# A change to a kernel

A Trainium2 kernel in raw Bass. Each change is traced through the code before it is run; then its result is given, and at the end why.

## The inputs

From the reference program:

~~~python
D_MODEL = 1024
BATCH = 1
SEQ = 256
DEPTH = 2
GRID_W = 64
HEAD_DIM = 64
EPS = 1e-6
ROPE_THETA = 10000.0
Q_BLOCK = 128
NEG_INF = -1e30
NA_HEADS = 4
NA_WIN_ROWS = 8
NA_WIN_COLS = 16
GQA_Q_HEADS = 6
GQA_KV_HEADS = 2
DIL_GROUPS = ((128, 1), (512, 4), (2048, 16))
DIL_HEADS_PER_GROUP = 2
DIL_HEADS = len(DIL_GROUPS) * DIL_HEADS_PER_GROUP
QA_W = NA_HEADS * HEAD_DIM
QB_W = GQA_Q_HEADS * HEAD_DIM
QC_W = DIL_HEADS * HEAD_DIM
KA_W = NA_HEADS * HEAD_DIM
KB_W = GQA_KV_HEADS * HEAD_DIM
KC_W = DIL_HEADS * HEAD_DIM
Q_W = QA_W + QB_W + QC_W
KV_W = KA_W + KB_W + KC_W
N_BRANCHES = 3
GATE_W = N_BRANCHES * D_MODEL
IN_W = Q_W + 2 * KV_W + GATE_W
BR_A = NA_HEADS * HEAD_DIM
BR_B = GQA_Q_HEADS * HEAD_DIM
BR_C = DIL_HEADS_PER_GROUP * HEAD_DIM
BRANCH_W = BR_A + BR_B + BR_C
FFN_DIM = 2816
N_EXPERTS = 8
TOP_K = 2
EXPERT_DIM = 3584
kernel_name = 'hybrid_gated_mixer_encoder'
_drawn_inputs = setup_inputs
def setup_inputs(seed: int = 0) -> dict:
    key = jax.random.key(seed)
    ks = jax.random.split(key, 12)
    n_dense = (DEPTH + 1) // 2
    n_moe = DEPTH // 2
    f32 = jnp.float32
    nrm = jax.random.normal
    x = nrm(ks[0], (BATCH, SEQ, D_MODEL), f32)
    norm_gains = 1.0 + 0.1 * nrm(ks[1], (DEPTH, 2, D_MODEL), f32)
    w_in = nrm(ks[2], (DEPTH, D_MODEL, IN_W), f32) * D_MODEL ** -0.5
    qk_gains = 1.0 + 0.1 * nrm(ks[3], (DEPTH, 3, 2, HEAD_DIM), f32)
    na_rpb = 0.1 * nrm(ks[4], (DEPTH, NA_HEADS, 2 * NA_WIN_ROWS - 1, 2 * NA_WIN_COLS - 1), f32)
    branch_scale = jnp.concatenate([
        jnp.full((BR_A,), BR_A ** -0.5, f32),
        jnp.full((BR_B,), BR_B ** -0.5, f32),
        jnp.full((BR_C,), BR_C ** -0.5, f32)])
    w_branch = nrm(ks[5], (DEPTH, BRANCH_W, D_MODEL), f32) * branch_scale[None, :, None]
    w_out = nrm(ks[6], (DEPTH, D_MODEL, D_MODEL), f32) * D_MODEL ** -0.5
    ffn_w_gu = nrm(ks[7], (n_dense, D_MODEL, 2 * FFN_DIM), f32) * D_MODEL ** -0.5
    ffn_w_down = nrm(ks[8], (n_dense, FFN_DIM, D_MODEL), f32) * FFN_DIM ** -0.5
    moe_router = nrm(ks[9], (n_moe, D_MODEL, N_EXPERTS), f32) * D_MODEL ** -0.5
    moe_w_gu = nrm(ks[10], (n_moe, N_EXPERTS, D_MODEL, 2 * EXPERT_DIM), f32) * D_MODEL ** -0.5
    moe_w_down = nrm(ks[11], (n_moe, N_EXPERTS, EXPERT_DIM, D_MODEL), f32) * EXPERT_DIM ** -0.5
    return {'x': x, 'norm_gains': norm_gains, 'w_in': w_in, 'qk_gains': qk_gains,
            'na_rpb': na_rpb, 'w_branch': w_branch, 'w_out': w_out,
            'ffn_w_gu': ffn_w_gu, 'ffn_w_down': ffn_w_down, 'moe_router': moe_router,
            'moe_w_gu': moe_w_gu, 'moe_w_down': moe_w_down}
def setup_inputs(seed=0):
    import zlib
    import numpy as np
    out = dict(_drawn_inputs(seed))
    spreads = {}
    factors = {}
    for name, (base, spread) in spreads.items():
        noise = np.random.default_rng([zlib.crc32(name.encode()), seed]).standard_normal(out[name].shape)
        drawn = base * np.exp(spread * noise) if base else spread * noise
        out[name] = __import__('jax').numpy.asarray(drawn.astype(out[name].dtype))
    for name, factor in factors.items():
        out[name] = (out[name] * factor).astype(out[name].dtype)
    return out
~~~

## The kernel

This version passes the check below. Parts that the changes do not touch are left out, as marked.

~~~python
from contextlib import ExitStack
import numpy as np
import concourse.bass as bass
from concourse import mybir
F32 = mybir.dt.float32
F32R = mybir.dt.float32r
I32 = mybir.dt.int32
ALU = mybir.AluOpType
ACT = mybir.ActivationFunctionType
AX_X = mybir.AxisListType.X
P = 128
SEQ, D_MODEL, DEPTH = 256, 1024, 2
BLOCKS = SEQ // P
DC = D_MODEL // P
HEAD = 64
GRID_W = 64
GRID_ROWS = SEQ // GRID_W
EPS = 1e-6
SCALE = HEAD ** -0.5
NEG = -1e30
NA_HEADS, NA_WIN_ROWS, NA_WIN_COLS = 4, 8, 16
RPB_ROWS, RPB_COLS = 2 * NA_WIN_ROWS - 1, 2 * NA_WIN_COLS - 1
GQA_Q, GQA_KV = 6, 2
GQA_REP = GQA_Q // GQA_KV
DIL_GROUPS = ((128, 1), (512, 4), (2048, 16))
DIL_PER_GROUP = 2
DIL_HEADS = len(DIL_GROUPS) * DIL_PER_GROUP
Q_HEADS = NA_HEADS + GQA_Q + DIL_HEADS
K_HEADS = NA_HEADS + GQA_KV + DIL_HEADS
QK_HEADS = Q_HEADS + K_HEADS
Q_W, KV_W = Q_HEADS * HEAD, K_HEADS * HEAD
QK_W = Q_W + KV_W
QKV_W = Q_W + 2 * KV_W
GATE_W = 3 * D_MODEL
BRANCH_W = (NA_HEADS + GQA_Q + DIL_PER_GROUP) * HEAD
OC = BRANCH_W // P
FFN = 2816
EXPERTS, EXPERT_DIM = 8, 3584
SLOTS = 96
CAPS = (96, 64, 96, 96, 96, 96, 96, 64)
ROUNDS = 1 + -(-(SEQ - min(CAPS)) // SLOTS)
TILE = 2048
COLS = 512
QKV_TILES = 2 * QKV_W // COLS
GATE_TILES = GATE_W // 256
BRANCH_TILES = D_MODEL // 256
OUT_TILES = DC // 2
FFN_COLS = 256
FFN_STEPS = FFN // FFN_COLS
DENSE_RING = 6
HI_RING = 3
TOKENS = 32
TOKEN_GROUPS = SLOTS // TOKENS
GROUPS = [cap // TOKENS for cap in CAPS]
SMALL = [p for p in range(EXPERTS) if CAPS[p] < SLOTS]
UNWRITTEN = [p for p in SMALL if p < EXPERTS - 1]
Y_ZEROED = 16 * (1 + len(UNWRITTEN))
STREAMS = 4
PARTS = 2
Y_STREAM = D_MODEL // STREAMS
STREAM = (COLS, EXPERT_DIM // STREAMS - COLS)
ACT_COL = (0, STREAM[0])
CHUNKS = [STREAMS * width // P for width in STREAM]
PART_COL = (0, STREAMS * STREAM[0])
MOE_RING = 16
SCATTER_BANKS = ((3, 4, 5, 2), (6, 7, 0, 1))
SINGLES = 4
C_IDENT = 0
C_TRI = C_IDENT + P
C_ONES = C_TRI + P
C_IOTA = C_ONES + P
C_IOTA8 = C_IOTA + SLOTS
C_SPARE = C_IOTA8 + EXPERTS
C_BAND = C_SPARE + 2 * BLOCKS
C_MOD4 = C_BAND + BLOCKS * SEQ
C_MOD16 = C_MOD4 + 4
C_COLM = C_MOD16 + 16
C_ROPE = C_COLM + GRID_W
C_ZERO = C_ROPE + 2 * 2 * BLOCKS * HEAD
C_END = C_ZERO + D_MODEL
ROWS = SLOTS
NO_ROW = EXPERTS * ROWS
NO_Y = NO_ROW - ROWS
# ... lines 84 to 99 left out
UNITS = softmax_units()
NU = len(UNITS)
NV = NU // 2
DUOS = [(v, g) for v in range(NV) for g in range(len(UNITS[2 * v][0]))]
ND_DUOS = len(DUOS)
NS = 2 * ND_DUOS
MASKED = 2 * len([v for v, _ in DUOS if UNITS[2 * v][3] != "B"])
QKT_PAIRS = QK_HEADS // 4
QKT_BANKS = (6, 7, 2, 3)
Q_PAIRS = Q_HEADS // 4
QKT_DVE = [g for g in range(Q_PAIRS, QKT_PAIRS) if (g - Q_PAIRS) % 2 == 0]
QKT_ACT = [g for g in range(QKT_PAIRS) if g not in QKT_DVE]
HEAD_TILES = -(-QK_HEADS // 8)
GATE_PAIRS = GATE_W // (2 * P)
EARLY_PAIRS = 2
GATE_CHUNKS = [6, 4] + [2] * (NV + 1 - 2)
GATE_AT = [range(2 * EARLY_PAIRS + sum(GATE_CHUNKS[:v]), 2 * EARLY_PAIRS + sum(GATE_CHUNKS[:v + 1])) for v in range(NV + 1)]
def dense_tiles():
    tiles = []
    for layer in range(DEPTH):
# ... lines 120 to 133 left out
def down_tiles():
    tiles = [(0, c, 2) for c in range(0, CHUNKS[0], 2)]
    tiles += [(1, c, 1) for c in range(SINGLES)]
    return tiles + [(1, c, 2) for c in range(SINGLES, CHUNKS[1], 2)]
DOWN = down_tiles()
def y_order(groups):
    return (2, 0, 1) if groups == TOKEN_GROUPS else (0, 1)
def moe_tiles():
    tiles = []
    for part in range(PARTS):
        for kind in "gu":
            tiles += [(kind, part, c) for c in range(DC)]
    return tiles + [("d", t, 0) for t in range(len(DOWN))]
DENSE = dense_tiles()
MOE = moe_tiles()
ND = len(DENSE)
PLACE = {t: n for n, t in enumerate(DENSE)}
WIDTH = [OC * 256 if kind == "branch" else TILE for kind, _, _ in DENSE]
MOE_TILES = len(MOE)
MOE_PLACE = {t: j for j, t in enumerate(MOE)}
def build(nc, x_in, norm_gains, w_in, qk_gains, na_rpb, w_branch, w_out, ffn_w_gu, ffn_w_down,
          moe_router, moe_w_gu, moe_w_down, constants, out):
    assert GATE_AT[-1].stop == 2 * GATE_PAIRS
    assert ND % HI_RING == 0 and MOE_TILES % MOE_RING == 0
    attn_slots = (C_ZERO - C_BAND + BLOCKS * KV_W + QK_HEADS // 2 * SEQ + BLOCKS * NA_HEADS * SEQ + 6 * SEQ
                  + 8 * BLOCKS * HEAD) // TILE
    before_merge = DENSE_RING - 2
# ... lines 161 to 165 left out
    with ExitStack() as ctx:
        def sb(name, cols, dt=F32, scope=ctx):
            return scope.enter_context(nc.sbuf_tensor(name, [P, cols], dt))
        def sb_split(name, cols):
            with ExitStack() as scope:
                raw = sb(name, cols, F32, scope)
            return raw, sb(name + "_lo", cols, F32R)
        def sem(name):
            return ctx.enter_context(nc.semaphore(name))
        bank = [ctx.enter_context(nc.psum_tensor(f"bank{i}", [P, 512], F32)) for i in range(8)]
        w_hi_raw, w_hi = sb_split("w_hi", HI_RING * TILE)
        slots = [sb_split(f"w_slot{i}", TILE) for i in range(DENSE_RING)]
        (a_raw, a_hi), (a2_raw, a_lo) = sb_split("a", DC * SEQ), sb_split("a2", DC * SEQ)
        (b_raw, b_hi), (b2_raw, b_lo) = sb_split("b", DC * SEQ), sb_split("b2", DC * SEQ)
        x_sb = sb("x_sb", BLOCKS * D_MODEL)
        h_sb = sb("h_sb", BLOCKS * D_MODEL)
        cst = sb("cst", C_BAND)
        qk_gain = sb("qk_gain", 6 * HEAD)
# ... lines 184 to 203 left out
        picked_rows = nc.dram_tensor("picked_rows", (NO_ROW + 2 * SEQ, D_MODEL), F32).ap()
        y_rows = nc.dram_tensor("y_rows", (NO_Y + 1, D_MODEL), F32).ap()
        with ExitStack() as early:
            attn_cst = sb("attn_cst", C_ZERO - C_BAND, F32, early)
            v_area = sb("v_area", BLOCKS * KV_W, F32, early)
            qkT_area = sb("qkT_area", QK_HEADS // 2 * SEQ, F32, early)
            bias_sb = sb("bias_sb", BLOCKS * NA_HEADS * SEQ, F32, early)
            probT_rope = sb("probT_rope", 6 * SEQ + 4 * 2 * BLOCKS * HEAD, F32, early)
            gate_area = sb("gate_area", 3 * DC * SEQ, F32, early)
            soft_area = sb("soft_area", 2 * BLOCKS * 3 * SEQ, F32, early)
        slots += [sb_split(f"w_slot{i}", TILE) for i in range(DENSE_RING, MOE_RING - 2)]
        late = sb("late", D_MODEL)
        (y_raw, y_hi), y_lo = sb_split("y", TOKEN_GROUPS * Y_STREAM), sb("y_lo_part", TOKEN_GROUPS * Y_STREAM, F32R)
        placeT = sb("placeT", TOKEN_GROUPS * SEQ, F32R)
        raw_slot = [raw[:, :] for raw, _ in slots] + [w_hi_raw[:, s * TILE:(s + 1) * TILE] for s in range(2)]
        lo_slot = [lo[:, :] for _, lo in slots]
        hi_slot = [w_hi[:, s * TILE:(s + 1) * TILE] for s in range(HI_RING)]
        v_sb = v_area[:, :].rearrange("p (b n) -> p b n", b=BLOCKS)
        gatesT = gate_area[:, :].rearrange("p (i t) -> p i t", t=SEQ)
        qk_sb = gate_area[:, 3 * DC * SEQ - BLOCKS * QK_W:].rearrange("p (b n) -> p b n", b=BLOCKS)
        x = x_sb[:, :].rearrange("p (b n) -> p b n", b=BLOCKS)
        h = h_sb[:, :].rearrange("p (b n) -> p b n", b=BLOCKS)
        def pair(hi, lo, n, inner):
            return [v[:, 0:n].rearrange("p (c t) -> p c t", t=inner) for v in (hi, lo)]
        hT = [pair(a_hi, a_lo, DC * SEQ, SEQ), pair(b_hi, b_lo, DC * SEQ, SEQ)]
        oT = pair(b_hi, b_lo, OC * SEQ, SEQ)
        mergedT = pair(a_hi, a_lo, DC * SEQ, SEQ)
        ffn_actT = [v.rearrange("p (s j) t -> p s j t", s=2) for v in pair(a_hi, a_lo, 4 * SEQ, SEQ)]
        picked = a_raw[0:SLOTS, 0:D_MODEL]
        pickedT = a_raw[:, D_MODEL:D_MODEL + DC * SLOTS].rearrange("p (c t) -> p c t", t=SLOTS)
        came = [a_raw[:, 0:D_MODEL], w_hi_raw[:, 2 * TILE:2 * TILE + D_MODEL], w_hi_raw[:, 2 * TILE + D_MODEL:], late[:, :]]
        actT = [v[:, 0:TOKEN_GROUPS * width].rearrange("p (b c t) -> p b c t", b=TOKEN_GROUPS, t=TOKENS)
                for v, width in zip((b_raw, a2_raw), STREAM)]
        act_width = sum(STREAM)
        act_rows = [a2_raw[:, TILE - act_width:], b2_raw[:, 0:act_width], b2_raw[:, act_width:2 * act_width]]
        qkT = qkT_area[:, :].rearrange("p (c t) -> p c t", t=SEQ)
        bias = bias_sb[:, :].rearrange("p (b h k) -> p b h k", b=BLOCKS, h=NA_HEADS)
        score_area, prob_area = [soft_area[:, i * 6 * SEQ:(i + 1) * 6 * SEQ] for i in range(2)]
        square = [score_area[:, i * COLS:(i + 1) * COLS] for i in range(2)]
        gate_y = [a[:, 0:2 * SEQ].rearrange("p (b t) -> p b t", b=2) for a in (score_area, prob_area)]
        gate_yc = [a[:, 2 * SEQ:3 * SEQ] for a in (score_area, prob_area)]
        gate_yab = [a[:, 3 * SEQ:4 * SEQ] for a in (score_area, prob_area)]
        gate_sum = [a[:, 4 * SEQ:5 * SEQ] for a in (score_area, prob_area)]
        rope_a, rope_b = prob_area, probT_rope[:, 0:6 * SEQ]
        probT = probT_rope[:, 0:8 * SEQ].rearrange("p (s e c t) -> p s e c t", s=2, e=2, c=2)
        tab = probT_rope[:, 6 * SEQ:].rearrange("p (k s b d) -> p k s b d", k=4, s=2, b=BLOCKS)
        qkg = qk_gain[:, :].rearrange("p (a b d) -> p a b d", a=3, b=2)
        gains = gainT[:, :].rearrange("p (k c) -> p k c", c=DC)
        router, *router_parts = [v[:, :].rearrange("p (c e) -> p c e", c=DC) for v in (router_sb, router_hi, router_lo)]
        ss = head_ss[:, :].rearrange("p (b h) -> p b h", b=BLOCKS)
# ... lines 254 to 259 left out
        ones = cst[:, C_ONES:C_ONES + P]
        iota = cst[:, C_IOTA:C_IOTA + SLOTS]
        spare_row = cst[:, C_SPARE:C_BAND]
        iota8 = cst[:, C_IOTA8:C_IOTA8 + EXPERTS]
# ... lines 264 to 266 left out
        colmask = attn_cst[:, C_COLM - C_BAND:C_ROPE - C_BAND]
        rope_cs = attn_cst[:, C_ROPE - C_BAND:C_ZERO - C_BAND].rearrange("p (r s b d) -> p r s b d", r=2, s=2, b=BLOCKS)
        ffn_act = [score_area[:, i * 512:(i + 1) * 512] for i in range(2)]
        at = [TOKEN_GROUPS * STREAM[0]]
        def cut(n):
            at[0] += n
            return b_raw[:, at[0] - n:at[0]]
        gain_row = late[:, :]
        choose = cut(BLOCKS * SLOTS).rearrange("p (b t) -> p b t", b=BLOCKS)
        logitsT = cut(SEQ)[0:EXPERTS, :]
        gate_now = cut(BLOCKS)
        def route_tile(i):
            return route[:, i * BLOCKS * EXPERTS:(i + 1) * BLOCKS * EXPERTS].rearrange("p (b e) -> p b e", b=BLOCKS)
# ... lines 280 to 292 left out
        def pick_tile(i):
            return pick[:, i * BLOCKS:(i + 1) * BLOCKS]
# ... lines 295 to 329 left out
        last_y_done, last_y_copied = sem("last_y_done"), sem("last_y_copied")
        rows_zeroed, ranks_ready, dispatched, picked_loaded = (
            sem("rows_zeroed"), sem("ranks_ready"), sem("dispatched"), sem("picked_loaded"))
        banks_read = sem("banks_read")
        placeT_done, placeT_ready = sem("placeT_done"), sem("placeT_ready")
# ... lines 335 to 341 left out
        OVER = ROUNDS > 1
        def used(layer, kind, i):
            return PLACE[(kind, layer, i)] + 1
        def moe_used(item, j):
            return item * MOE_TILES + (ND + j + 1)
        def ffn_bank(s, g):
            return bank[g] if s == 0 else bank[4 + 2 * (s % 2) + g]
        def score_bank(d, e):
            return bank[2 * (d % 2) + e] if DUOS[d][0] == 0 else bank[e]
        def pv_bank(v):
            return bank[3 - v % 2]
        def branch_banks(m):
            return (bank[4], bank[5]) if m % 2 else (bank[6], bank[7])
        def soft(u):
            v, e = divmod(u, 2)
            n = len(UNITS[u][0]) * SEQ
            base = e * BLOCKS * n if v == 0 else v % 3 * 4 * SEQ + e * BLOCKS * n
            return soft_area[:, base:base + BLOCKS * n].rearrange("p (b k) -> p b k", b=BLOCKS)
        def tiles_of(v):
            return [(g, e) for g in range(len(UNITS[2 * v][0])) for e in range(2)]
        def first_tile(v):
            return 2 * DUOS.index((v, 0))
        def probT_of(v, g, e):
            return probT[:, (g if v == 0 else v) % 2, e]
        def prob_bank(v, k):
            return bank[(6, 7, 2)[k % 3]] if v == 0 else bank[6 + k]
        def o_place(u):
            col = UNITS[u][2]
            return slice(col % P, col % P + HEAD), col // P
        def by_expert(rows):
            return rows[0:rows.shape[0] // ROWS * ROWS, :].rearrange("(e t) n -> e t n", t=ROWS)
        def landed(item, j):
            return item * (16 * MOE_TILES // MOE_RING) + 16 * (dense_loads[moe_slot(j)] + j // MOE_RING + 1)
        def act_cols(b, part):
            return act_rows[b][:, ACT_COL[part]:ACT_COL[part] + STREAM[part]]
        def y_place(b):
            return bank[(6, 7, 2)[b]][:, 0:Y_STREAM]
        def units(item, first):
            if first:
                return PARTS * sum(GROUPS[:item])
            return item * (PARTS * TOKEN_GROUPS) - PARTS * (EXPERTS * TOKEN_GROUPS - sum(GROUPS))
        def y_units(item, first):
            return 0 if first else (on_chip(item) - 1) * TOKEN_GROUPS - (TOKEN_GROUPS - GROUPS[-1])
        def on_chip(item):
            return item - (EXPERTS - 2)
        def moe_slot(j):
            return slot_order[j % MOE_RING]
        def split_hi(act, n, landed, raw, free):
            act.wait_ge(*landed)
            if free is not None:
                act.wait_ge(w_used, free)
            nc.scalar.copy(hi_slot[n % HI_RING][:, 0:WIDTH[n]], raw[:, 0:WIDTH[n]]).then_inc(hi_ready, 1)
        def split_lo(eng, n, slot, hi_count, begun=False):
            eng.wait_ge(hi_ready, hi_count)
            cols = slice(WIDTH[n] // 2 if begun else 0, WIDTH[n])
            raw, hi, lo = [v[:, cols] for v in (raw_slot[slot], hi_slot[n % HI_RING], lo_slot[slot])]
            eng.tensor_tensor(lo, raw, hi, ALU.subtract).then_inc(lo_ready, 1)
        class Splitter:
            def __init__(self, eng, part):
                self.eng, self.part, self.next, self.begun = eng, part, 0, False
            def dense(self, upto):
                for n in range(self.next, min(upto, ND)):
                    slot = n % DENSE_RING
                    if self.part == "hi":
                        split_hi(self.eng, n, (slot_landed[slot], 16 * (n // DENSE_RING + 1)), raw_slot[slot],
                                 n - HI_RING + 1 if n >= HI_RING else None)
                    else:
                        split_lo(self.eng, n, slot, n + 1, self.begun)
                    self.next, self.begun = n + 1, False
            def dense_half(self, upto):
                self.dense(upto - 1)
                n = self.next
                if n < upto and not self.begun:
                    self.eng.wait_ge(hi_ready, n + 1)
                    cols = slice(0, WIDTH[n] // 2)
                    self.eng.tensor_tensor(lo_slot[n % DENSE_RING][:, cols], raw_slot[n % DENSE_RING][:, cols],
                                           hi_slot[n % HI_RING][:, cols], ALU.subtract)
                    self.begun = True
        def passes(eng, first_picks, body, next_round=None):
            def one_round(first_item, first):
                first_picks(first_item, first)
                if first:
                    for e in range(EXPERTS - 1):
                        body(first_item + e, e, True, first)
                else:
                    with eng.Fori(0, EXPERTS - 1) as e:
                        body(first_item + e, e, True, first)
                body(first_item + (EXPERTS - 1), EXPERTS - 1, False, first)
            one_round(0, True)
            if OVER:
                eng.wait_ge(most_ready, 1)
                count = eng.value_load(most[0:1, 0:1], min_val=0, max_val=2 * SEQ)
                with eng.If(count > SLOTS):
                    for r in range(1, ROUNDS):
                        if next_round is not None:
# ... lines 437 to 439 left out
        def _(sp):
            def source(kind, layer, n):
                def rows(w):
                    return w.rearrange("(c p) n -> p c n", p=P)
# ... lines 444 to 456 left out
            for b in range(BLOCKS):
                sp.dma_start(x[:, b, :], x_in[b * P:(b + 1) * P, :]).then_inc(x_loaded[b], 16)
            sp.dma_start(cst[:, C_IDENT:C_TRI], constants[:, C_IDENT:C_TRI]).then_inc(ident_loaded, 16)
            sp.dma_start(gain_rows[0:2 * DEPTH * DC, :], norm_gains.rearrange("l k (c p) -> (l k c) p", p=P))\
                .then_inc(gains_loaded, 16)
            for n, tile in enumerate(DENSE):
                if n == 2:
                    gains_by_layer = qk_gains.rearrange("l a b d -> l (a b d)")
                    sp.dma_start(qk_gain[:, :], gains_by_layer[0].partition_broadcast(P))\
                        .then_inc(qk_gain_loaded, 16)
                    sp.dma_start(attn_cst[:, :], constants[:, C_BAND:C_ZERO]).then_inc(cst_loaded, 16)
                    sp.dma_start(cst[:, C_TRI:], constants[:, C_TRI:C_BAND]).then_inc(cst_loaded, 16)
                    sp.dma_start(router, moe_router[0].rearrange("(c p) e -> p c e", p=P)).then_inc(router_loaded, 16)
                src = source(*tile)
# ... lines 471 to 474 left out
                    .then_inc(slot_landed[n % DENSE_RING], 16)
            def load_tile(j, e):
                kind, t, c = MOE[j]
                slot = moe_slot(j)
                if kind != "d":
                    col = PART_COL[t] + (EXPERT_DIM if kind == "u" else 0)
                    width = STREAMS * STREAM[t]
                    sp.dma_start(raw_slot[slot][:, 0:width], moe_w_gu[0, e][c * P:(c + 1) * P, col:col + width])\
                        .then_inc(slot_landed[slot], 16)
                    return
                part, first, n = DOWN[t]
                rows = moe_w_down[0, e][PART_COL[part]:PART_COL[part] + STREAMS * STREAM[part], :]
                sp.dma_start(raw_slot[slot][:, 0:n * D_MODEL].rearrange("p (c n) -> p c n", c=n),
                             rows.rearrange("(p c) n -> p c n", p=P)[:, first:first + n, :]).then_inc(slot_landed[slot], 16)
            def load_first(before, e):
                for j in range(MOE_RING):
                    sp.wait_ge(w_used, moe_used(before, MOE_TILES - MOE_RING + j))
                    load_tile(j, e)
            def load_picked(item):
                sp.wait_ge(dispatched, 16 * 2 * BLOCKS)
                sp.wait_ge(picked_done, item * 2 + 2)
                n = CAPS[item + 1]
                sp.dma_start(picked[0:n, :], by_expert(picked_rows)[item + 1][0:n, :]).then_inc(picked_loaded, 16)
            def load_rest(item, e, pick_next=False):
                for j in range(MOE_RING, MOE_TILES):
                    sp.wait_ge(w_used, moe_used(item, j - MOE_RING))
                    load_tile(j, e)
                    if pick_next and j == MOE_TILES // 2:
                        load_picked(item)
            def load_round(first_item, first):
                if not first:
                    with sp.Fori(0, EXPERTS - 1) as e:
                        load_rest(first_item + e, e)
                        load_first(first_item + e, e + 1)
                expert = EXPERTS - 1
                if first:
                    expert = 0
                    for p in range(EXPERTS - 1):
                        load_rest(p, expert, True)
                        sp.wait_ge(who_ready, 1)
                        expert = sp.value_load(who[0:1, p + 1:p + 2], min_val=0, max_val=EXPERTS - 1)
                        load_first(p, expert)
                        sp.wait_ge(y_copied, p * 2 + 4)
                        rows = by_expert(y_rows)[p][0:CAPS[p], :].rearrange("(b p) n -> p b n", p=TOKENS)
                        for s in range(STREAMS):
                            ys = y_raw[s * TOKENS:(s + 1) * TOKENS, 0:GROUPS[p] * Y_STREAM]
# ... lines 521 to 535 left out
            if OVER:
                sp.wait_ge(most_ready, 1)
                count = sp.value_load(most[0:1, 0:1], min_val=0, max_val=2 * SEQ)
                with sp.If(count > SLOTS):
                    for r in range(1, ROUNDS):
                        load_first(r * EXPERTS - 1, 0)
# ... lines 542 to 546 left out
        def _(pool):
            steps = [0]
            def own(ins):
                steps[0] += 1
                ins.then_inc(pool_step, 1)
                pool.wait_ge(pool_step, steps[0])
            own(nc.gpsimd.memset(neg_half[:, :], -0.5))
            def load_bias(layer):
                table = na_rpb[layer, 0:1, 0, 0:1]
                for b in range(BLOCKS):
                    for half in range(P // GRID_W):
                        r = b * (P // GRID_W) + half
                        for head in range(NA_HEADS):
# ... lines 560 to 563 left out
                            dst = bias[half * GRID_W:(half + 1) * GRID_W, b, head, :]
                            pool.dma_start(dst.rearrange("p (r c) -> p r c", c=GRID_W), src)\
                                .then_inc(bias_loaded, 16)
            def norm_power(k):
                for b in range(BLOCKS):
                    first, second = [sumsq[:, 2 * b + half:2 * b + half + 1] for half in range(2)]
                    pool.wait_ge(sumsq_done, 2 * BLOCKS * k + 2 * b + 2)
                    own(nc.gpsimd.tensor_scalar(first, first, second, EPS, ALU.add, ALU.add))
                    nc.gpsimd.tensor_tensor(rstd[:, b:b + 1], first, neg_half[:, 0:1], ALU.pow).then_inc(rstd_ready, 1)
            def head_power(layer, n):
                lo, hi = 8 * n, min(8 * n + 8, QK_HEADS)
                pool.wait_ge(ss_done, 8 * layer + 2 * n + 2)
                v = ss[:, :, lo:hi]
                own(nc.gpsimd.tensor_scalar(v, v, 1.0 / HEAD, EPS, ALU.mult, ALU.add))
                half = neg_half[:, 0:BLOCKS * (hi - lo)].rearrange("p (b h) -> p b h", b=BLOCKS)
                nc.gpsimd.tensor_tensor(hr[:, :, lo:hi], v, half, ALU.pow).then_inc(head_rstd_ready, 1)
            def rope_tables(layer):
                pool.wait_ge(qk_gain_loaded, 16 * (layer + 1))
                if layer == 0:
                    pool.wait_ge(cst_loaded, 2 * 16)
                else:
                    pool.wait_ge(qk_ready, 4 * layer)
                last = None
                for br in range(2):
# ... lines 588 to 602 left out
            def bias_mask(layer):
                pool.wait_ge(bias_loaded, 16 * BLOCKS * 2 * NA_HEADS * (layer + 1))
                v = bias_sb[:, :].rearrange("p (n c) -> p n c", c=GRID_W)
                nc.gpsimd.tensor_tensor(v, v, colmask.unsqueeze(1).broadcast_to([P, v.shape[1], GRID_W]),
                                        ALU.add).then_inc(bias_ready, 1)
            for layer in range(DEPTH):
# ... lines 609 to 617 left out
                if layer + 1 < DEPTH:
                    pool.wait_ge(score_masked, MASKED * (layer + 1))
                    load_bias(layer + 1)
                norm_power(2 * layer + 1)
                if layer + 1 < DEPTH:
                    pool.wait_ge(ffn_act_ready, FFN_STEPS // 2)
                    bias_mask(layer + 1)
            pool.wait_ge(gain_row_loaded, 16)
            pool.wait_ge(xT_done, 4 * 2 * DEPTH)
            for b in range(BLOCKS):
                nc.gpsimd.tensor_tensor(h[:, b, :], h[:, b, :], gain_row, ALU.mult).then_inc(h_scaled, 1)
            pool.wait_ge(ranks_ready, 1)
            pool.wait_ge(position_ready, 1)
            ranks = rank_x.rearrange("p e b -> p b e")
            own(nc.gpsimd.tensor_scalar(row_at, position.unsqueeze(1).broadcast_to([P, BLOCKS, EXPERTS]),
                                        float(ROWS), None, ALU.mult))
            own(nc.gpsimd.tensor_tensor(row_at, row_at, ranks, ALU.add))
            own(nc.gpsimd.tensor_tensor(rank, ranks, cap.unsqueeze(1).broadcast_to([P, BLOCKS, EXPERTS]), ALU.subtract))
            own(nc.gpsimd.tensor_scalar(rank, rank, 0.0, 2.0 * NO_ROW, ALU.is_ge, ALU.mult))
            own(nc.gpsimd.tensor_tensor(row_at, row_at, rank, ALU.add))
            for k, onehot in enumerate((is_first, is_second)):
                own(nc.gpsimd.tensor_tensor(row_of[:, k], row_at, onehot, ALU.mult))
            for n in (EXPERTS // 2, EXPERTS // 4, 1):
                v = row_of.rearrange("p k b e -> p (k b) e")
                total = row_f.unsqueeze(2) if n == 1 else v[:, :, 0:n]
                own(nc.gpsimd.tensor_tensor(total, v[:, :, 0:n], v[:, :, n:2 * n], ALU.add))
            for i in range(2 * BLOCKS):
                own(nc.gpsimd.tensor_scalar(rows_i[:, i:i + 1], row_f[:, i:i + 1], spare_row[:, i:i + 1], None, ALU.min))
            own(nc.gpsimd.tensor_scalar(came_i[:, :], row_f, float(NO_Y), None, ALU.min))
            pool.wait_ge(rows_zeroed, 16 * 3)
            pool.wait_ge(h_scaled, BLOCKS)
            for k in range(2):
                for b in range(BLOCKS):
                    i = k * BLOCKS + b
                    nc.gpsimd.indirect_dma_start(picked_rows, bass.IndirectOffsetOnAxis(ap=rows_i[:, i:i + 1], axis=0),
                                                 h[:, b, :], None).then_inc(dispatched, 16)
            pool.wait_ge(picked_done, 2 * EXPERTS)
            pool.wait_ge(y_stored, Y_ZEROED + 16 * STREAMS * (EXPERTS - 1))
            for i in range(2 * BLOCKS):
                nc.gpsimd.indirect_dma_start(came[i], None, y_rows,
                                             bass.IndirectOffsetOnAxis(ap=came_i[:, i:i + 1], axis=0)).then_inc(came_ready, 16)
        @block.scalar
        def _(act):
            gains_by_layer = qk_gains.rearrange("l a b d -> l (a b d)")
            split = Splitter(act, "hi")
            def norm_squares(k):
                for b in range(BLOCKS):
                    if k == 0:
                        act.wait_ge(x_loaded[b], 16)
                    for half in range(2):
                        if k:
                            act.wait_ge(x_ready, 4 * (k - 1) + 2 * b + half + 1)
                            act.wait_ge(rstd_ready, BLOCKS * k)
                        cols = slice(half * 512, (half + 1) * 512)
                        nc.scalar.activation(h[:, b, cols], x[:, b, cols], ACT.Square, scale=D_MODEL ** -0.5,
                                             accum_out=sumsq[:, 2 * b + half:2 * b + half + 1]).then_inc(sumsq_done, 1)
            def hT_hi(k):
                for c in range(DC):
                    if c < 4:
                        act.wait_ge(xT_done, 4 * k + c + 1)
                    else:
                        act.wait_ge(hT_ready, DC * k + c - 3)
                    if k == 0 and c == 0:
                        act.wait_ge(gainT_ready, 1)
                    nc.scalar.activation(hT[k % 2][0][:, c, :], bank[4 + c % 4][:, c // 4 * SEQ:(c // 4 + 1) * SEQ],
                                         ACT.Copy, scale=gains[:, k, c:c + 1]).then_inc(hT_hi_ready, 1)
# ... lines 684 to 707 left out
            def gate_out(layer, p):
                last_tile = used(layer, "gate", p)
                split.dense(last_tile + 1)
                act.wait_ge(w_used, last_tile)
                nc.scalar.copy(gatesT[:, 2 * p:2 * p + 2, :].rearrange("p i t -> p (i t)"),
                               bank[4 + p % 2][:, :]).then_inc(gate_copied, 1)
            def exponents(layer, u):
                v, e = divmod(u, 2)
                act.wait_ge(max_ready, NU * layer + u + 1)
                for b in range(BLOCKS):
                    if UNITS[u][3] == "B":
                        src, scale = score_bank(DUOS.index((v, 0)), e)[:, b * SEQ:(b + 1) * SEQ], SCALE
                    else:
                        src, scale = soft(u)[:, b, :], 1.0
                    last = nc.scalar.activation(soft(u)[:, b, :], src, ACT.Exp, bias=nmax[:, u, b:b + 1], scale=scale,
                                                accum_out=esum[:, u, b:b + 1])
                last.then_inc(exp_done, 1)
            def probT_out(layer, v, part):
                for k in part:
                    g, e = tiles_of(v)[k]
                    act.wait_ge(probT_done, NS * layer + first_tile(v) + k + 1)
                    if v == 0 and g == 2:
                        act.wait_ge(first_pv_done, layer + 1)
                    elif v or layer:
                        act.wait_ge(pv_done, NV * layer + (v - 1 if v >= 2 else v))
                    nc.scalar.copy(probT_of(v, g, e).rearrange("p c t -> p (c t)"),
                                   prob_bank(v, k)[:, :]).then_inc(probT_ready, 1)
            def oT_hi_part(layer, v):
                act.wait_ge(pv_done, NV * layer + v + 1)
                places = [o_place(2 * v + e) for e in range(2)]
                if places[0][1] == places[1][1]:
                    places = [(slice(0, P), places[0][1])]
                for rows, chunk in places:
                    last = nc.scalar.copy(oT[0][rows, chunk, :], pv_bank(v)[rows, 0:SEQ])
                last.then_inc(oT_hi_ready, 1)
            def sigmoid(layer, m):
                v = gatesT[:, m:3 * DC:DC, :]
                nc.scalar.activation(v, v, ACT.Sigmoid).then_inc(sigmoid_done, 1)
            def merged_hi_part(layer, m):
                act.wait_ge(merged_sum, DC * layer + m + 1)
                nc.scalar.copy(mergedT[0][:, m, :], gate_sum[m % 2]).then_inc(merged_hi_ready, 1)
            for layer in range(DEPTH):
# ... lines 750 to 796 left out
                    sigmoid(layer, m)
                    merged_hi_part(layer, m - 2)
                split.dense(used(layer, "out", OUT_TILES - 1))
                for m in range(DC - 2, DC):
                    merged_hi_part(layer, m)
                split.dense(used(layer, "out", OUT_TILES - 1) + 2)
                if layer == DEPTH - 1:
                    act.wait_ge(merged_ready, DEPTH * DC)
                    act.dma_start(gain_row, norm_gains[layer, 1].partition_broadcast(P)).then_inc(gain_row_loaded, 16)
                norm_squares(2 * layer + 1)
                hT_hi(2 * layer + 1)
                if layer % 2 == 0:
                    for s in range(FFN_STEPS):
                        gate_tile = used(layer // 2, "g", s)
                        split.dense(gate_tile + 2)
                        if layer == 0 and 2 <= s < 5:
                            n = NO_ROW // (3 * P)
                            act.dma_start(
                                picked_rows[(s - 2) * n * P:(s - 1) * n * P, :].rearrange("(e p) n -> p e n", p=P),
                                constants[:, C_ZERO:C_END].unsqueeze(1).broadcast_to([P, n, D_MODEL]))\
                                .then_inc(rows_zeroed, 16)
                        if layer == 0 and s == 5:
                            act.dma_start(y_rows[NO_Y:NO_Y + 1, :], constants[0:1, C_ZERO:C_END]).then_inc(y_stored, 16)
                            for p in UNWRITTEN:
                                act.dma_start(by_expert(y_rows)[p][CAPS[p]:ROWS, :],
                                              constants[0:ROWS - CAPS[p], C_ZERO:C_END]).then_inc(y_stored, 16)
                        act.wait_ge(w_used, gate_tile)
                        if s >= 2:
                            act.wait_ge(ffn_act_ready, s - 1)
                        nc.scalar.activation(ffn_act[s % 2], ffn_bank(s, 0)[:, :], ACT.Silu)\
                            .then_inc(ffn_silu_done, 1)
                    split.dense(used(layer // 2, "d", FFN_STEPS - 1) + 2)
            act.wait_ge(gap_ready, 1)
            nc.scalar.activation(pick_tile(5), pick_tile(4), ACT.Exp).then_inc(gap_exp, 1)
            def picked_out(item, n):
                for g in range(2):
                    act.wait_ge(picked_done, item * 2 + (g + 1))
                    nc.scalar.copy(pickedT[:, 4 * g:4 * g + 4, 0:n],
                                   bank[g][:, 0:4 * SLOTS].rearrange("p (c t) -> p c t", c=4)[:, :, 0:n])\
                        .then_inc(picked_ready, 1)
            def first_picks(item, first):
                picked_out(item, SLOTS)
            def expert(item, e, more, first):
                groups = GROUPS[e] if first else TOKEN_GROUPS
# ... lines 841 to 845 left out
                if more:
                    act.wait_ge(w_used, moe_used(item, MOE_PLACE[("u", PARTS - 1, DC - 1)]))
                    picked_out(item + 1, CAPS[e + 1] if first else SLOTS)
                if first:
                    act.wait_ge(y_stored, item * 16 * STREAMS + Y_ZEROED)
# ... lines 851 to 864 left out
        def _(dve):
            steps = [0]
            def own(ins):
                steps[0] += 1
                ins.then_inc(dve_step, 1)
                dve.wait_ge(dve_step, steps[0])
# ... lines 871 to 888 left out
            def head_sums(layer, i):
                n, b = i // 2, i % 2
                heads = min(8, QK_HEADS - 8 * n)
                dve.wait_ge(square_done, 8 * layer + i + 1)
                nc.vector.tensor_reduce(ss[:, b, 8 * n:8 * n + heads],
                                        square[i % 2][:, 0:heads * HEAD].rearrange("p (h d) -> p h d", d=HEAD),
                                        AX_X, ALU.add).then_inc(ss_done, 1)
# ... lines 896 to 974 left out
            def normalise(layer, u):
                dve.wait_ge(exp_done, NU * layer + u + 1)
                own(nc.vector.reciprocal(rsum[:, u, :], esum[:, u, :]))
                for b in range(BLOCKS):
                    last = nc.vector.tensor_scalar(soft(u)[:, b, :], soft(u)[:, b, :], rsum[:, u, b:b + 1], None, ALU.mult)
                last.then_inc(prob_ready, 1)
            def oT_lo_part(layer, v):
                dve.wait_ge(oT_hi_ready, NV * layer + v + 1)
                places = [o_place(2 * v + e) for e in range(2)]
                if places[0][1] == places[1][1]:
                    places = [(slice(0, P), places[0][1])]
                for rows, chunk in places:
                    last = nc.vector.tensor_tensor(oT[1][rows, chunk, :], pv_bank(v)[rows, 0:SEQ], oT[0][rows, chunk, :],
                                                   ALU.subtract)
                last.then_inc(oT_ready, 1)
# ... lines 990 to 1005 left out
            def merged_lo_part(layer, m):
                dve.wait_ge(merged_hi_ready, DC * layer + m + 1)
                nc.vector.tensor_tensor(mergedT[1][:, m, :], gate_sum[m % 2], mergedT[0][:, m, :], ALU.subtract)\
                    .then_inc(merged_ready, 1)
            def split_router():
                dve.wait_ge(router_loaded, 16)
                nc.vector.tensor_copy(router_hi[:, :], router_sb[:, :]).then_inc(router_hi_ready, 1)
                dve.wait_ge(router_hi_ready, 1)
                nc.vector.tensor_tensor(router_lo[:, :], router_sb[:, :], router_hi[:, :], ALU.subtract).then_inc(router_ready, 1)
            def add_residual(k, last_tile):
                for i in range(4):
                    if i < 3:
                        dve.wait_ge(residual_done, 3 * k + i + 1)
                    else:
                        dve.wait_ge(w_used, last_tile)
                    v = x[:, i // 2, (i % 2) * 512:(i % 2 + 1) * 512]
                    nc.vector.tensor_tensor(v, v, bank[i][:, :], ALU.add).then_inc(x_ready, 1)
# ... lines 1023 to 1080 left out
            def spread(v):
                return v.unsqueeze(2).broadcast_to([P, BLOCKS, EXPERTS])
            def greatest(logits, value, index, onehot):
                own(nc.vector.tensor_reduce(value, logits, AX_X, ALU.max))
                own(nc.vector.tensor_tensor(eq, logits, spread(value), ALU.is_ge))
                own(nc.vector.scalar_tensor_tensor(out=cand, in0=eq, scalar=-float(EXPERTS),
                                                   in1=iota8.unsqueeze(1).broadcast_to([P, BLOCKS, EXPERTS]),
                                                   op0=ALU.mult, op1=ALU.add))
                own(nc.vector.tensor_reduce(index, cand, AX_X, ALU.min))
                own(nc.vector.tensor_tensor(onehot, cand, spread(index), ALU.is_equal))
# ... lines 1091 to 1114 left out
            def over_slots(v):
                return v.unsqueeze(2).broadcast_to([P, BLOCKS, SLOTS])
            def choose_tokens(ranks):
                nc.vector.tensor_tensor(choose, iota.unsqueeze(1).broadcast_to([P, BLOCKS, SLOTS]),
                                        over_slots(ranks), ALU.is_equal).then_inc(choose_ready, 1)
            def sort_experts():
# ... lines 1121 to 1128 left out
                nc.vector.tensor_scalar(highest, order, EXPERTS - 1.0, EXPERTS - 1.0, ALU.is_ge, ALU.mult)
                own(nc.vector.tensor_scalar(cap, order, len(SMALL) - 1.0, float(min(CAPS) - SLOTS), ALU.is_le, ALU.mult))
                own(nc.vector.tensor_scalar(cap, cap, float(SLOTS), None, ALU.add))
                own(nc.vector.tensor_tensor(position, order, lowest, ALU.add))
                own(nc.vector.tensor_tensor(position, position, highest, ALU.subtract))
                nc.vector.scalar_tensor_tensor(out=margin, in0=count, scalar=float(SLOTS), in1=cap,
                                               op0=ALU.add, op1=ALU.subtract).then_inc(position_ready, 1)
                dve.wait_ge(position_ready, 1)
# ... lines 1137 to 1147 left out
            def first_picks(item, first):
                choose_tokens(rank_x[:, 0, :])
                if first:
                    sort_experts()
            def expert(item, e, more, first):
                groups = GROUPS[e] if first else TOKEN_GROUPS
                def act_product(part):
                    dve.wait_ge(w_used, moe_used(item, MOE_PLACE[("u", part, DC - 1)]))
                    for b in range(groups):
                        dve.wait_ge(silu_done, units(item, first) + (part * groups + b + 1))
                        v = act_cols(b, part)
                        nc.vector.tensor_tensor(v, v, bank[3 + b][:, 0:STREAM[part]], ALU.mult).then_inc(act_ready, 1)
                def act_out(part):
                    for b in range(groups):
                        dve.wait_ge(act_ready, units(item, first) + (part * groups + b + 1))
                        nc.vector.transpose(actT[part][:, b], act_cols(b, part).rearrange("p (t c) -> p c t", t=TOKENS))\
                            .then_inc(actT_ready, 1)
                def add_rows(b):
                    dve.wait_ge(scattered, (on_chip(item) - 1) * BLOCKS + (b + 1))
                    for s in range(STREAMS):
                        v = x[:, b, s * Y_STREAM:(s + 1) * Y_STREAM]
                        nc.vector.scalar_tensor_tensor(out=v, in0=bank[SCATTER_BANKS[b][s]][:, 0:Y_STREAM],
                                                       scalar=gate_now[:, b:b + 1], in1=v,
                                                       op0=ALU.mult, op1=ALU.add).then_inc(banks_read, 1)
                def add_came(i):
                    k, b = divmod(i, BLOCKS)
                    dve.wait_ge(came_ready, 16 * 2 * BLOCKS)
                    nc.vector.scalar_tensor_tensor(out=x[:, b, :], in0=came[i], scalar=(w0, w1)[k][:, b:b + 1], in1=x[:, b, :],
                                                   op0=ALU.mult, op1=ALU.add).then_inc(dve_step, 1)
                    steps[0] += 1
                    dve.wait_ge(dve_step, steps[0])
# ... lines 1179 to 1211 left out
            def next_round(r):
                if r == 1:
                    nc.vector.tensor_tensor(rank_x, rank_x, cap.unsqueeze(2).broadcast_to([P, EXPERTS, BLOCKS]), ALU.subtract)\
                        .then_inc(expert_rank, 1)
                else:
                    nc.vector.tensor_scalar(rank_t, rank_t, -float(SLOTS), None, ALU.add).then_inc(expert_rank, 1)
                dve.wait_ge(expert_rank, r + 1)
            passes(dve, first_picks, expert, next_round)
            dve.drain().then_inc(x_final, 1)
        @block.tensor
        def _(pe):
            def parts(n, slot, c, width):
                return [v[:, 0:width].rearrange("p (c n) -> p c n", c=c) for v in (hi_slot[n % HI_RING], lo_slot[slot])]
            def dense_tile(kind, layer, i, chunks):
                n = PLACE[(kind, layer, i)]
                pe.wait_ge(lo_ready, n + 1)
                return parts(n, n % DENSE_RING, chunks, WIDTH[n])
            def moe_tile(item, kind, t, c):
                j = MOE_PLACE[(kind, t, c)]
                pe.wait_ge(slot_landed[moe_slot(j)], landed(item, j))
                return raw_slot[moe_slot(j)]
            def product(place, lhs, rhs, first, last):
                nc.tensor.matmul(place, lhs[0], rhs[0], start=first, stop=False)
                nc.tensor.matmul(place, lhs[0], rhs[1], start=False, stop=False)
                return nc.tensor.matmul(place, lhs[1], rhs[0], start=False, stop=last)
# ... lines 1237 to 1250 left out
            def project(out_ap, lhs, rhs, n):
                for c in range(n):
                    last = nc.tensor.matmul(out_ap, lhs(c), rhs(c), start=(c == 0), stop=(c == n - 1))
                return last
# ... lines 1255 to 1388 left out
                def project_out(n):
                    w = dense_tile("out", layer, n, 2)
                    pe.wait_ge(merged_ready, DC * layer + 2 * n + 2)
                    rows_product(mergedT, w, (2 * n, 2 * n + 1), n == 0, n == OUT_TILES - 1)
# ... lines 1393 to 1397 left out
            def rows_product(actT, w, chunks, first, last):
                for i in range(4):
                    tok, col = slice(i // 2 * P, (i // 2 + 1) * P), slice(i % 2 * 512, (i % 2 + 1) * 512)
                    for j in range(2):
                        ins = product(bank[i][:, :], (actT[0][:, chunks[j], tok], actT[1][:, chunks[j], tok]),
                                      (w[0][:, j, col], w[1][:, j, col]), first and j == 0, last and j == 1)
                    if last and i < 3:
                        ins.then_inc(residual_done, 1)
                ins.then_inc(w_used, 1)
# ... lines 1407 to 1420 left out
                def down(s):
                    w = dense_tile("d", layer, s, 2)
                    pe.wait_ge(ffn_act_ready, s + 1)
                    act = [v.rearrange("p s j t -> p (s j) t") for v in ffn_actT]
                    rows_product(act, w, (2 * (s % 2), 2 * (s % 2) + 1), s == 0, s == FFN_STEPS - 1)
# ... lines 1426 to 1454 left out
            def gather(item, first=False):
                pe.wait_ge(choose_ready, 1 if first else on_chip(item) + 1)
                for c in range(DC):
                    for b in range(BLOCKS):
                        last = nc.tensor.matmul(bank[c // 4][:, (c % 4) * SLOTS:(c % 4 + 1) * SLOTS],
                                                h[:, b, c * P:(c + 1) * P], choose[:, b, :],
                                                start=(b == 0), stop=(b == BLOCKS - 1))
                    if c % 4 == 3:
                        last.then_inc(picked_done, 1)
            def picked_transposes(item):
                pe.wait_ge(picked_loaded, item * 16)
                n = CAPS[item]
                for c in range(DC):
                    last = nc.tensor.transpose(bank[c // 4][:, (c % 4) * SLOTS:(c % 4) * SLOTS + n],
                                               picked[0:n, c * P:(c + 1) * P], ident[0:n, 0:n])
                    if c % 4 == 3:
                        last.then_inc(picked_done, 1)
            def first_picks(item, first):
                pe.wait_ge(h_scaled, BLOCKS)
                gather(item, first)
            def expert(item, e, more, first):
# ... lines 1476 to 1478 left out
                def places():
                    pe.wait_ge(choose_ready, on_chip(item) + 1)
                    for t in range(BLOCKS):
                        for b in range(groups):
                            col = b % 2 * SEQ + t * P
                            for s in range(STREAMS):
                                last = nc.tensor.matmul(bank[3 + b // 2][s * TOKENS:(s + 1) * TOKENS, col:col + P],
                                                        choose[:, t, b * TOKENS:(b + 1) * TOKENS], ident, start=True, stop=True)
                    last.then_inc(placeT_done, 1)
# ... lines 1488 to 1511 left out
                def down(t):
# ... lines 1513 to 1522 left out
                    for b in order:
                        for n in range(n_chunks):
                            for s in range(STREAMS):
                                col = n * D_MODEL + s * Y_STREAM
                                last = nc.tensor.matmul(y_place(b)[s * TOKENS:(s + 1) * TOKENS, :],
                                                        actT[part][:, b, first_chunk + n, :],
# ... lines 1529 to 1558 left out
def constant_table():
    t = np.zeros((P, C_END), np.float32)
    p = np.arange(P)
    t[:, C_IDENT:C_IDENT + P] = np.eye(P)
    t[:, C_TRI:C_TRI + P] = p[:, None] < p[None, :]
    t[:, C_ONES:C_ONES + P] = 1
    t[:, C_IOTA:C_IOTA + SLOTS] = np.arange(SLOTS)
    t[:, C_IOTA8:C_IOTA8 + EXPERTS] = np.arange(EXPERTS)
    t[:, C_SPARE:C_BAND] = NO_ROW + P * np.arange(2 * BLOCKS)[None, :] + p[:, None]
# ... lines 1568 to 1578 left out
    def angles(pos, dim):
        freq = (np.float32(10000.0) ** (-np.arange(0, dim, 2, dtype=np.float32) / np.float32(dim))).astype(np.float32)
        return pos.astype(np.float32)[:, None] * freq[None, :]
    for b in range(BLOCKS):
        pos = b * P + p
        row, col, line = angles(pos // GRID_W, HEAD // 2), angles(pos % GRID_W, HEAD // 2), angles(pos, HEAD)
# ... lines 1585 to 1590 left out
_INS = ["x", "norm_gains", "w_in", "qk_gains", "na_rpb", "w_branch", "w_out", "ffn_w_gu", "ffn_w_down",
        "moe_router", "moe_w_gu", "moe_w_down"]
def kernel(**inputs):
# ... lines 1594 to 1605 left out
    for name, a in arrays.items():
        args.append(nc.dram_tensor(name, a.shape, mybir.dt.from_np(a.dtype), kind="ExternalInput").ap())
    out = nc.dram_tensor("out_x", (SEQ, D_MODEL), F32, kind="ExternalOutput").ap()
# ... lines 1609 to 1612 left out
~~~

## The check

Each version is built for the chip and then run in the instruction-level simulator with its race detector on. The run must end, and the outputs must be finite and agree with the reference within bounds. A version can fail by a data race, a semaphore race, a deadlock, NaN or inf, wrong values, a read of memory that it has not written, or a refusal by the build. The simulator fills memory that was never written with NaN and refuses most reads of bytes that still belong to an earlier tile. The race detector takes semaphore waits and drains, with what follows from them, as order. Queue order serves between TensorE's matmuls and transposes, except in the row-tile case below; on another engine it does not order a compute instruction's write after an earlier compute instruction's read, whatever the distance. It also counts as data races, when nothing orders them, two engines on one PSUM bank and 32-partition quadrant, reads included; two matmuls from different row tiles of one tiling mode into one bank and quadrant; and two Pool instructions in which different Q7 cores both read or both write the same 16 partitions, the cores being counted from each operand's start partition. A wait on an engine's compute instruction covers its earlier compute instructions. Most reads of SBUF or PSUM bytes last written under another tensor's name are refused, padding included.

## Change 1, to the kernel above

~~~diff
--- before.py
+++ after.py
@@ -229,7 +229,7 @@
         oT = pair(b_hi, b_lo, OC * SEQ, SEQ)
         mergedT = pair(a_hi, a_lo, DC * SEQ, SEQ)
         ffn_actT = [v.rearrange("p (s j) t -> p s j t", s=2) for v in pair(a_hi, a_lo, 4 * SEQ, SEQ)]
-        picked = a_raw[0:SLOTS, 0:D_MODEL]
+        picked = a_raw[:, 0:D_MODEL]
         pickedT = a_raw[:, D_MODEL:D_MODEL + DC * SLOTS].rearrange("p (c t) -> p c t", t=SLOTS)
         came = [a_raw[:, 0:D_MODEL], w_hi_raw[:, 2 * TILE:2 * TILE + D_MODEL], w_hi_raw[:, 2 * TILE + D_MODEL:], late[:, :]]
         actT = [v[:, 0:TOKEN_GROUPS * width].rearrange("p (b c t) -> p b c t", b=TOKEN_GROUPS, t=TOKENS)
@@ -493,8 +493,8 @@
             def load_picked(item):
                 sp.wait_ge(dispatched, 16 * 2 * BLOCKS)
                 sp.wait_ge(picked_done, item * 2 + 2)
-                n = CAPS[item + 1]
-                sp.dma_start(picked[0:n, :], by_expert(picked_rows)[item + 1][0:n, :]).then_inc(picked_loaded, 16)
+                row = (item + 1) * ROWS
+                sp.dma_start(picked, picked_rows[row:row + P, :]).then_inc(picked_loaded, 16)
             def load_rest(item, e, pick_next=False):
                 for j in range(MOE_RING, MOE_TILES):
                     sp.wait_ge(w_used, moe_used(item, j - MOE_RING))
~~~

### Trace

1. The diff, hunk by hunk.
   - Hunk 1: the view `picked` grows from `a_raw[0:96, 0:1024]` to all 128 partitions.
   - Hunk 2: `load_picked` drops `n = CAPS[item + 1]`. It now copies `picked_rows[row:row + 128, :]` with `row = (item + 1) * 96`, still one DMA adding 16 to `picked_loaded`. No wait or PSUM bank changes.

2. Shape and bounds. The destination is [128, 1024] fp32 and the source is 128 rows of 1024. `picked_rows` has `NO_ROW + 2 * SEQ` = 768 + 512 = 1280 rows. Item 0 reads rows 96..223, item 3 reads 384..511 and item 6 reads 672..799. All are in bounds. The view allocates no space.

3. Do the rows that are used still arrive in place? Partition t receives row `(item+1)*96 + t`, which is what `by_expert(...)[item + 1][t]` gave. For a cap of 64, partitions 64..95 are extra; for every item, so are 96..127. `picked_transposes` reads `picked[0:n, ...]` with `n = CAPS[item]`, at most 96, and `ident[0:n, 0:n]`. The neighbour's rows therefore never enter a product, and the values are unchanged.

4. Is the larger SBUF write ordered? `pickedT` starts at column `D_MODEL`, so it is disjoint from columns 0..1023. The load for item + 1 waits for `picked_done >= item*2 + 2`, the transposes of this item. At item 0 that is 2 (`gather`), at item 3 it is 8, at item 6 it is 14. Partitions 96..127 of `a` earlier held `hT[0]`, `mergedT` and `ffn_actT`. Their last use is in the layer 1 merge and output product, whose residual feeds `x` and then the norm, `h_scaled` and `gather`; `picked_done` follows that chain. The later writer `came[0]` waits for `picked_done >= 2 * EXPERTS` = 16, after item 7's transposes, which waited for `picked_loaded >= 112`. This closes.

5. Is the DRAM read ordered after the scatters? `sp.wait_ge(dispatched, 16 * 2 * BLOCKS)` is 64, the full count of four indirect DMAs, the only ones adding to it. The Trainium skill's DMA page, "Two DMAs through the same engine are not ordered", names the full completion increment as the order. The scatters themselves waited for `rows_zeroed >= 48`. No race arises.

6. Who wrote every row now read? The zeroing uses `n = NO_ROW // (3 * P)` = 768 // 384 = 2. Step s = 2 writes rows 0..255, s = 3 writes 256..511 and s = 4 writes 512..767. Rows 768 and up are not zeroed. Items 0..5 read at most row 576 + 127 = 703, all written. Item 6 reads 672..799, so rows 768..799 depend on the scatters alone.

7. Can the scatters fill 768..799? `rows_i` is the minimum of `row_f` and `spare_row[:, i]`, where `t[:, C_SPARE:C_BAND] = NO_ROW + P * np.arange(2 * BLOCKS)[None, :] + p[:, None]`. Row 768 + p for p < 32 is reachable only from i = 0, token p of block 0, and only when its first pick overflows (`rank` is_ge 0 adds 1536 to `row_at`). The lines forming ranks are left out. Whatever their order, filling all 32 rows would need each of tokens 0..31 to have a first pick beyond a cap of 64 or 96. There are 512 picks over 8 experts, a mean of 64, against caps totalling 704. If ranks count earlier tokens, as `C_TRI` with `p[:, None] < p[None, :]` suggests, token p has rank at most p < 32 and none overflows. Rows 768..799 are then unwritten.

8. Is item 6 reached? `for p in range(EXPERTS - 1)` calls `load_rest(p, expert, True)` through p = 6, and `pick_next` fires at `j == MOE_TILES // 2`. MOE_TILES is 2·2·8 plus `len(DOWN)`. `CHUNKS` is [16, 12], giving 8 + 4 + 4 = 16 down tiles, 48 in all. At j = 24, inside 16..47, the DMA is issued. It is in the unconditional first round, so it always runs.

9. Does it matter that partitions 96..127 are never consumed? The output would stay finite, since step 3 keeps them out of the transposes and `came[0]` overwrites them. The DMA is itself a read, however, and its source includes 32 rows of an internal DRAM tensor that no instruction wrote. The check fails a version for reading memory it has not written. The 32 unwritten source rows would also hold the NaN fill.

10. Forecast. Bounds, ordering and used values close. The fault is item 6's `picked_rows[672:800, :]`, which reads past `NO_ROW` = 768 into spare rows left unwritten. It is met on every schedule, and should be refused as a read of never-written memory. Remaining doubts are whether a plain DMA from DRAM is policed this way, and whether it is reported as NaN instead.

Verdict before the run: it reads memory that it has not written, or goes out of bounds (chance of passing: 14 in 100).

### Result

The version produced NaN or inf.

~~~text
NonfiniteError: picked_rows has 32768 nan elements, 25%
~~~

## Trying a fix

Steps 6 and 7 found this. Item 6 reads `picked_rows[672:800, :]`, 128 * 1024 = 131072 elements; its unwritten rows 768..799 hold 32 * 1024 = 32768, the message's 25%. Zeroing them before the scatters keeps the full-partition load.

~~~diff
--- before.py
+++ after.py
@@ -645,5 +645,5 @@
                 own(nc.gpsimd.tensor_scalar(rows_i[:, i:i + 1], row_f[:, i:i + 1], spare_row[:, i:i + 1], None, ALU.min))
             own(nc.gpsimd.tensor_scalar(came_i[:, :], row_f, float(NO_Y), None, ALU.min))
-            pool.wait_ge(rows_zeroed, 16 * 3)
+            pool.wait_ge(rows_zeroed, 16 * 4)
             pool.wait_ge(h_scaled, BLOCKS)
             for k in range(2):
@@ -817,4 +817,6 @@
                                 .then_inc(rows_zeroed, 16)
                         if layer == 0 and s == 5:
+                            act.dma_start(picked_rows[NO_ROW:NO_ROW + P - ROWS, :],
+                                          constants[0:P - ROWS, C_ZERO:C_END]).then_inc(rows_zeroed, 16)
                             act.dma_start(y_rows[NO_Y:NO_Y + 1, :], constants[0:1, C_ZERO:C_END]).then_inc(y_stored, 16)
                             for p in UNWRITTEN:
~~~

The fourth zeroing DMA writes rows 768..799, and Pool now needs all 64 increments before any scatter; `dispatched` carries that order to the load. Every source row through 799 is then written. The step runs once, at layer 0, so the count is reachable and no SBUF is added. The remaining risk is a left-out use of `rows_zeroed` or of partitions 96..127 of `a`, neither of which looks likely. Chance of passing: 92 in 100.

The patched version passed the check.

The run confirms that zeroing 32 rows at s == 5 and raising the Pool wait to 64 pass together; neither hunk was tested alone, and the patched version was not run on a chip. The used values stay as they were, so this quiets the check over rows that nothing consumes. All of change 1 is kept, at the price of one more DMA before the scatters. The forecast's doubt about left-out uses did not materialise in this run.

## Why change 1 failed

The deciding rule comes from the check and the message: never-written memory is NaN, and a plain DMA source holding NaN is reported, whether or not the copied rows are used. The earlier kernel was protected by `by_expert(...)[item + 1][0:n, :]`, which ended at row 735 for the last expert, below `NO_ROW`.

By the code only the checker objects; no chip run is shown.

The trace in hindsight. The cause was right. Steps 6 to 8 decided it, and hold: where the zeroing ends, which rows item 6 reads, and that the load is unconditional. Recounted: 48 tiles with the load at j = 24, caps totalling 704, and `picked_loaded` 112 all hold.

Step 10 is false in "should be refused as a read of never-written memory": the run reported the NaN elements of `picked_rows` instead. Step 10 had kept that as a doubt.

The result settles that a plain DMA's DRAM source is inspected and that none of the 32 rows came out finite. Step 7's rank order rested on left-out lines; the share of NaN fits its conclusion that no token among 0..31 overflowed. The patched version fills those rows before the scatters, so it does not rest on that rank order.

To carry over. When a DMA with a per-item row count is widened to a fixed count above the row pitch, here 128 rows over 96, compute the last item's end row and compare it with where the initialising writes stop, even if the extra rows are never consumed.
